# A change to a kernel

A Trainium2 kernel in Tile. Each change is traced through the code before it is run; then its result is given, and at the end why.

## The inputs

From the reference program:

~~~python
D_MODEL = 1024
BATCH = 1
SEQ = 512
DEPTH = 2
GRID_W = 64
CTX_LEN = 256
N_MIXERS = 2
HGRN_HEAD_DIM = 128
HGRN_HEADS = D_MODEL // HGRN_HEAD_DIM
CHUNK = 64
CONV_WIDTH = 3
D_FF = 4 * D_MODEL
N_REC_LAYERS = (DEPTH + N_MIXERS - 1) // N_MIXERS
N_CONV_LAYERS = DEPTH // N_MIXERS
EPS = 1e-6
kernel_name = 'hybrid_hgrn2_shortconv_dit'
_first_inputs = setup_inputs
_narrow_inputs = setup_inputs
_drawn_inputs = setup_inputs
def setup_inputs(seed: int = 0) -> dict:
    key = jax.random.key(seed)
    ks = jax.random.split(key, 19)
    nrm = jax.random.normal
    f32 = jnp.float32
    d = D_MODEL
    return {
        'x': nrm(ks[0], (BATCH, SEQ, d), f32),
        'c': nrm(ks[1], (BATCH, d), f32),
        'ctx': nrm(ks[2], (BATCH, CTX_LEN, d), f32),
        'c_ctx': nrm(ks[3], (d,), f32),
        'ada_w': nrm(ks[4], (DEPTH, d, 6 * d), f32) * (0.5 * d ** -0.5),
        'ada_b': 0.02 * nrm(ks[5], (DEPTH, 6 * d), f32),
        'norm1': 1.0 + 0.02 * nrm(ks[6], (DEPTH, d), f32),
        'norm2': 1.0 + 0.02 * nrm(ks[7], (DEPTH, d), f32),
        'norm_f': 1.0 + 0.02 * nrm(ks[8], (d,), f32),
        'mlp_w1': nrm(ks[9], (DEPTH, d, D_FF), f32) * d ** -0.5,
        'mlp_w2': nrm(ks[10], (DEPTH, D_FF, d), f32) * D_FF ** -0.5,
        'hgrn_w_in': nrm(ks[11], (N_REC_LAYERS, d, 5 * d), f32) * d ** -0.5,
        'hgrn_lb': nrm(ks[12], (2, N_REC_LAYERS, d), f32),
        'hgrn_gnorm': 1.0 + 0.02 * nrm(ks[13], (N_REC_LAYERS, d), f32),
        'hgrn_w_out': nrm(ks[14], (N_REC_LAYERS, d, d), f32) * d ** -0.5,
        'conv_w_in': nrm(ks[15], (N_CONV_LAYERS, d, 3 * d), f32) * d ** -0.5,
        'conv_w': nrm(ks[16], (N_CONV_LAYERS, CONV_WIDTH, d), f32) * CONV_WIDTH ** -0.5,
        'conv_b': 0.02 * nrm(ks[17], (N_CONV_LAYERS, d), f32),
        'conv_w_out': nrm(ks[18], (N_CONV_LAYERS, d, d), f32) * d ** -0.5,
    }
def setup_inputs(seed=0):
    import zlib
    import numpy as np
    out = dict(_first_inputs(seed))
    spreads = {}
    factors = {}
    for name, (base, spread) in spreads.items():
        noise = np.random.default_rng([zlib.crc32(name.encode()), seed]).standard_normal(out[name].shape)
        drawn = base * np.exp(spread * noise) if base else spread * noise
        out[name] = __import__('jax').numpy.asarray(drawn.astype(out[name].dtype))
    for name, factor in factors.items():
        out[name] = (out[name] * factor).astype(out[name].dtype)
    return out
def setup_inputs(seed=0):
    out = dict(_narrow_inputs(seed))
    wider = {'ctx': 12.0,
     'c_ctx': 12.0,
     'norm1': 5.23,
     'norm2': 4.9,
     'norm_f': 3.4,
     'hgrn_gnorm': 12.0,
     'conv_b': 11.34}
    for name, times in wider.items():
        mean = out[name].mean()
        out[name] = (mean + times * (out[name] - mean)).astype(out[name].dtype)
    return out
def setup_inputs(seed=0):
    import zlib
    import numpy as np
    out = dict(_drawn_inputs(seed))
    spreads = {}
    factors = {}
    for name, (base, spread) in spreads.items():
        noise = np.random.default_rng([zlib.crc32(name.encode()), seed]).standard_normal(out[name].shape)
        drawn = base * np.exp(spread * noise) if base else spread * noise
        out[name] = __import__('jax').numpy.asarray(drawn.astype(out[name].dtype))
    for name, factor in factors.items():
        out[name] = (out[name] * factor).astype(out[name].dtype)
    return out
~~~

## The kernel

This version passes the check below. Parts that the changes do not touch are left out, as marked.

~~~python
from contextlib import ExitStack
import concourse.bass as bass
import concourse.tile as tile
from concourse import mybir
from concourse.masks import make_identity
from concourse._compat import with_exitstack
F32 = mybir.dt.float32
F32R = mybir.dt.float32r
U8 = mybir.dt.uint8
AF = mybir.ActivationFunctionType
ALU = mybir.AluOpType
PSUM = bass.MemoryType.PSUM
DRAM = bass.MemoryType.DRAM
NOSYNC = mybir.DependencyInfo(mybir.DependencyClass.NoSync, mybir.DependencyReason.DATA)
P = 128
D = 1024
KT = D // P
KH = KT // 2
SEQ = 512
CTX = 256
DFF = 4096
GRID_W = 64
EPS = 1e-6
HEADS = 8
CB = 256
QS = 2.0 ** -60
HALVES = ((0, 256), (256, 512))
FULL = ((0, 512),)
LOGEXP = "natural_log_exp_and_others"
@with_exitstack
def dit_kernel(ctx, tc, x, c, ctx_in, c_ctx, ada_w, ada_b, norm1, norm2, norm_f, mlp_w1, mlp_w2,
               hgrn_w_in, hgrn_lb, hgrn_gnorm, hgrn_w_out, conv_w_in, conv_w, conv_b, conv_w_out, out):
    nc = tc.nc
    const = ctx.enter_context(tc.tile_pool(name="const", bufs=1))
    act = ctx.enter_context(tc.tile_pool(name="act", bufs=KT))
    tmp = ctx.enter_context(tc.tile_pool(name="tmp", bufs=2))
    rawp = ctx.enter_context(tc.tile_pool(name="rawp", bufs=4))
    dram = ctx.enter_context(tc.tile_pool(name="dram", bufs=4, space=DRAM))
    ps_mm = ctx.enter_context(tc.tile_pool(name="ps_mm", bufs=4, space=PSUM))
    ps_st = ExitStack()
    ps_g = ps_st.enter_context(tc.tile_pool(name="ps_g", bufs=2, space=PSUM))
    ps_a = ps_st.enter_context(tc.tile_pool(name="ps_a", bufs=2, space=PSUM))
    hgs = ExitStack()
    was = ExitStack()
    wpool = [was.enter_context(tc.tile_pool(name="wa", bufs=3, side="right"))]
    hcp = hgs.enter_context(tc.tile_pool(name="hcp", bufs=KT))
    sts = ExitStack()
    st = sts.enter_context(tc.tile_pool(name="st", bufs=1))
    def mm_tile(name):
        return ps_mm.tile([P, 512], F32, tag="mm", name=name)
    def a_tile(name):
        return ps_a.tile([P, 512], F32, tag="a", name=name)
    def g_tile(name):
        return ps_g.tile([P, 512], F32, tag="g", name=name)
    def sm_tile(name):
        return ps_sm.tile([P, 512], F32, tag="sm", name=name)
    class Tables:
        def __init__(self):
            self.prev, self.cur = [], []
        def add(self, ins):
            for p in self.prev:
                tc.add_manual_dep(ins.ins, p.ins.name, NOSYNC, reason="table order")
            self.cur.append(ins)
        def switch(self, table=None):
            if self.cur:
                self.prev, self.cur = self.cur, []
            if table is not None:
                self.add(nc.scalar.preload_act_table_set(table))
                self.prev, self.cur = self.cur, []
    tables = Tables()
    weight_dma = [None]
    def dma_w(dst, src):
        ins = nc.sync.dma_start(dst, src)
        if weight_dma[0] is not None:
            tc.add_manual_dep(ins.ins, weight_dma[0].ins.name, NOSYNC, reason="load order")
        return ins
    def dma_next(dst, src):
        weight_dma[0] = dma_w(dst, src)
    def act_fn(*a, **k):
        ins = nc.scalar.activation(*a, **k)
        tables.add(ins)
        return ins
    NT, NCT = SEQ // P, CTX // P
    rowsA = st.tile([P, P], F32, name="rowsA")
    rowsB = st.tile([P, P], F32, name="rowsB")
# ... lines 86 to 90 left out
    c_raw = st.tile([P, 2, KT], F32, name="c_raw")
    dma_next(c_raw[:, 0, :], c.rearrange("o (p j) -> p (o j)", j=KT))
    dma_next(c_raw[:, 1, :], c_ctx.rearrange("(p j) -> p j", j=KT))
    def ada_chunk(k):
        halves = []
        for h in range(2):
            t = st.tile([P, KH, CB], F32, tag="raw0", name=f"adaw{k}_{h}", bufs=5)
            for v in range(2):
                dma_next(t[:, :, v * P:(v + 1) * P], ada_w[0][:, v * D + k * P:v * D + (k + 1) * P]
                         .rearrange("(p j) c -> p j c", j=KT)[:, h * KH:(h + 1) * KH, :])
            halves.append(t)
        return halves
    ada_raw, ada_parts, ada_ps = {0: ada_chunk(0)}, {}, {}
    xt = [st.tile([P, D], F32, tag="xt", name=f"xt{t}", bufs=4) for t in range(NT)]
    for t in range(NT):
        dma_next(xt[t], x[0, t * P:(t + 1) * P, :])
    VA = {}
    na = 0
    later_rows = []
    for nm, ap in (("norm1", n1),
# ... lines 111 to 116 left out
        n = ap.shape[0]
        later_rows.append((rowsA[na:na + n, :], ap))
        VA[nm] = na
        na += n
    ident = const.tile([P, P], F32, name="ident")
    make_identity(nc, ident)
    ones = const.tile([P, P], F32, name="ones")
    nc.gpsimd.memset(ones, 1.0)
    one1 = ones[:, 0:1]
    one_r = const.tile([P, 1], F32R, name="one_r")
    nc.vector.tensor_copy(one_r, one1)
    sel = const.tile([4, 2], F32, name="sel")
    nc.vector.tensor_tensor(out=sel, in0=ident[0:4, 0:2], in1=ident[0:4, 2:4], op=ALU.add)
    eps_t = const.tile([P, 1], F32, name="eps_t")
    nc.gpsimd.memset(eps_t, EPS)
    mz = const.tile([P, SEQ + 1], F32, name="mz")
# ... lines 133 to 137 left out
    for d in range(2):
        mf = st.tile([P, P], F32, name=f"mf{d}")
# ... lines 140 to 143 left out
        mu = const.tile([P, 4, P], U8, name=f"mu{d}")
        nc.vector.tensor_copy(mu, mf.unsqueeze(1).broadcast_to([P, 4, P]))
        pm.append(mu)
    scm = []
    for i in range(2):
        t = const.tile([P, 4, P], F32, name=f"scm{i}")
        nc.gpsimd.memset(t, 0.0)
        scm.append(t)
    cs = const.tile([P, KT, 2], F32, name="cs")
    cs_r = st.tile([P, KT, 4], F32R, name="cs_r")
# ... lines 154 to 159 left out
    xT = [const.tile([P, SEQ], F32, name=f"xT{k}") for k in range(KT)]
    pins = {}
    def pin(*names):
        for a, b in zip(names, names[1:]):
            tc.add_manual_dep(pins[b].ins, pins[a].ins.name, NOSYNC, reason="order")
    def rsqrt(v, w, name, n, pool=None):
        if pool is None:
            y0 = tmp.tile([P, 512], F32, tag="y0", name=f"y0_{name}", bufs=2)[:, 0:w]
            t0 = tmp.tile([P, 512], F32, tag="nt", name=f"nt_{name}", bufs=3)[:, 0:w]
        else:
            y0 = pool.tile([P, w], F32, tag="ry", name=f"y0_{name}", bufs=2)
            t0 = pool.tile([P, w], F32, tag="rt", name=f"nt_{name}", bufs=2)
        act_fn(y0, v, AF.Ln, bias=eps_t, scale=1.0 / n)
        pins["exp"] = act_fn(y0, y0, AF.Exp, scale=-0.5)
        nc.vector.tensor_scalar(out=t0, in0=v, scalar1=-0.5 / n, scalar2=-0.5 * EPS, op0=ALU.mult, op1=ALU.add)
        nc.vector.tensor_tensor(out=t0, in0=t0, in1=y0, op=ALU.mult)
        nc.vector.tensor_tensor(out=t0, in0=t0, in1=y0, op=ALU.mult)
        pins["y0"] = nc.vector.scalar_tensor_tensor(out=y0, in0=t0, scalar=1.5, in1=y0, op0=ALU.add, op1=ALU.mult)
        return y0
    def split(t, c0, c1, shift, hi, lo, eng=nc.vector):
        if shift is None:
            nc.scalar.copy(hi[:, c0:c1], t)
            eng.tensor_tensor(out=lo[:, c0:c1], in0=t, in1=hi[:, c0:c1], op=ALU.subtract)
        else:
            i0 = nc.scalar.activation(hi[:, c0:c1], t, AF.Identity, bias=shift)
            i1 = nc.vector.scalar_tensor_tensor(out=lo[:, c0:c1], in0=t, scalar=shift, in1=hi[:, c0:c1],
                                           op0=ALU.add, op1=ALU.subtract)
            return i0, i1
    def h_pair(name, pool=None):
        pool = act if pool is None else pool
        return (pool.tile([P, SEQ], F32R, tag="h_hi", name=f"{name}_hi"),
                pool.tile([P, SEQ], F32R, tag="h_lo", name=f"{name}_lo"))
    ss = st.tile([P, NT + NCT], F32, name="ss")
    def rstd_rows(tiles, o):
        for i, t in enumerate(tiles):
            sq = st.tile([P, D], F32, tag="sqst", name="sqst", bufs=1)
            nc.scalar.activation(sq, t, AF.Square, accum_out=ss[:, o + i:o + i + 1])
        n = len(tiles)
        r = rsqrt(ss[:, o:o + n], n, f"st{o}", D, st)
        ps = a_tile(f"rb{o}")
        for i in range(n):
            nc.tensor.matmul(ps[:, i * P:(i + 1) * P], lhsT=r[:, i:i + 1].broadcast_to([P, P]), rhs=ident,
                             start=True, stop=True)
        rb = st.tile([P, n * P], F32, name=f"rb{o}")
        pins["rb"] = nc.scalar.copy(rb, ps[:, 0:n * P])
        return rb
    n_first = [0]
    def split_first(raw, name):
        hi = st.tile([P, KH, CB], F32R, tag="s_hi", name=f"hi_{name}", bufs=3)
        lo = st.tile([P, KH, CB], F32R, tag="s_lo", name=f"lo_{name}", bufs=3)
        i0 = nc.scalar.copy(hi, raw)
        n_first[0] += 1
        eng = nc.gpsimd if n_first[0] == 2 else nc.vector
        i1 = eng.tensor_tensor(out=lo, in0=raw, in1=hi, op=ALU.subtract)
        pins[name + "_hi"], pins[name + "_lo"] = i0, i1
        return hi, lo
    def first_parts(k):
        raws = ada_raw.get(k) or ada_chunk(k)
        with tc.high_priority():
            ada_parts[k] = [part for h in range(2) for part in split_first(raws[h], f"adst{k}_{h}")]
    def first_rows(k):
        ps = ada_ps[k] = a_tile(f"adst{k}")
        parts = ada_parts.pop(k)
        for i, part in enumerate(parts):
            for j in range(KH):
                nc.tensor.matmul(ps[0:4, 0:CB], lhsT=cs_r[:, i // 2 * KH + j, :], rhs=part[:, j, :],
                                 start=(i + j == 0), stop=(i == len(parts) - 1 and j == KH - 1))
    def transposed(ps, k, tiles):
        for i, t in enumerate(tiles):
            nc.tensor.transpose(ps[:, i * P:(i + 1) * P], t[:, k * P:(k + 1) * P], ident)
        return ps[:, 0:len(tiles) * P]
    colsA = const.tile([P, P], F32, name="colsA")
    colsB = const.tile([P, P], F32, name="colsB")
    vps = a_tile("vps")
    nc.tensor.transpose(vps[:, 0:nb + KT], rowsB[0:nb + KT, :], ident[0:nb + KT, 0:nb + KT])
    nc.vector.tensor_copy(colsB[:, 0:nb + KT], vps[:, 0:nb + KT])
    cols1 = colsB[:, nb:nb + KT]
# ... lines 237 to 240 left out
    for k in range(KT):
        ps = transposed(g_tile("tr") if k in (4, 5) else mm_tile("tr"), k, xt)
        pins[f"xT{k}"] = (nc.scalar.copy if k % 2 == 0 else nc.vector.tensor_copy)(xT[k], ps)
    def vecA(nm, i=0, n=KT):
        o = VA[nm] + i * KT
        return colsA[:, o:o + n]
    def split_half(raw, name, early=False, eng=nc.vector):
        with tc.high_priority():
            hi, lo = [st.tile([P, KH, CB], F32R, tag="xt", name=f"{n}_{name}", bufs=4) if early else
                      wpool[0].tile([P, KH, CB], F32R, tag=n, name=f"{n}_{name}") for n in ("whi", "wlo")]
            pins[name] = nc.scalar.copy(hi, raw)
            eng.tensor_tensor(out=lo, in0=raw, in1=hi, op=ALU.subtract)
        return hi, lo
    def load_half(name, *srcs, **kw):
        raw = rawp.tile([P, KH, CB], F32, tag="raw", name=f"raw_{name}")
        w = CB // len(srcs)
        for i, src in enumerate(srcs):
            dma_next(raw[:, :, i * w:(i + 1) * w], src.rearrange("(k p) c -> p k c", p=P))
        return split_half(raw, name, **kw)
    def load_block(name, *srcs, **kw):
        return [load_half(f"{name}_{h}", *(s[h * KH * P:(h + 1) * KH * P, :] for s in srcs), **kw) for h in range(2)]
    def mm_part(ps, w, ms, rhs, ks, c0, c1, first, last):
        whi, wlo = w
        for k in ks:
            kk = k % KH
            nc.tensor.matmul(ps, lhsT=whi[:, kk, ms], rhs=rhs[k][0][:, c0:c1], start=(k == first), stop=False)
            nc.tensor.matmul(ps, lhsT=whi[:, kk, ms], rhs=rhs[k][1][:, c0:c1], start=False, stop=False)
        for k in ks:
            kk = k % KH
            ins = nc.tensor.matmul(ps, lhsT=wlo[:, kk, ms], rhs=rhs[k][0][:, c0:c1], start=False, stop=(k == last))
        return ins
    def mslice(mi):
        return slice(mi * P, (mi + 1) * P)
    def block_products(w, rhs, consume, name, c0, c1, m=0):
        pss = [mm_tile(f"ps_{name}") for _ in range(2)]
        for h in range(2):
            for mi in range(2):
                mm_part(pss[mi][:, 0:c1 - c0], w[h], mslice(mi), rhs, range(h * KH, (h + 1) * KH), c0, c1, 0, KT - 1)
        for mi in range(2):
            consume(m + mi, pss[mi][:, 0:c1 - c0], c0, c1)
    def stage(srcs, rhs, consume, name, first=0, last=0, done=None):
        n = len(srcs)
        groups = ([list(range(first))] if first else []) + [[i] for i in range(first, n - last)] + \
            ([list(range(n - last, n))] if last else [])
        for gi, g in enumerate(groups):
            halved = (first > 1 and gi == 0) or (last and gi == len(groups) - 1)
            eng = nc.gpsimd if first and gi < 2 else nc.vector
            ws = [load_block(f"{name}{i}", srcs[i][0], eng=eng) for i in g]
            for (c0, c1) in (HALVES if halved else FULL):
                for w, i in zip(ws, g):
                    block_products(w, rhs, consume, f"{name}{i}", c0, c1, srcs[i][1])
                if last and gi == len(groups) - 1 and done is not None:
                    done(c0, c1)
            tick(len(g))
    ada_cols = {}
    ada_queue = []
    hold_ada = [True]
    ada_after = [None]
    ada_open = []
    def ada_unit(l, v, j, stt):
        raw = rawp.tile([P, 1, D], F32, tag="araw", name=f"ada_{l}_{v}_{j}", bufs=2)
        dma_w(raw, ada_w[l][:, v * D:(v + 1) * D].rearrange("(p j) c -> p j c", j=KT)[:, j:j + 1, :])
        if j == 0:
            stt["acc"] = tmp.tile([P, D], F32, tag="ada_acc", name=f"acc_{l}_{v}", bufs=1)
        acc = stt["acc"]
        if j == 0:
            ins = nc.vector.tensor_scalar(out=acc, in0=raw[:, 0, :], scalar1=cs[:, 0, 0:1], scalar2=None, op0=ALU.mult)
        else:
            ins = nc.vector.scalar_tensor_tensor(out=acc, in0=raw[:, 0, :], scalar=cs[:, j, 0:1], in1=acc,
                                                 op0=ALU.mult, op1=ALU.add)
        if ada_after[0] is not None:
            tc.add_manual_dep(ins.ins, ada_after[0].ins.name, NOSYNC, reason="order")
        if j == KT // 2:
            ada_finish(ins)
        if j < KT - 1:
            return
        hi = wpool[0].tile([P, KH, CB], F32R, tag="whi", name=f"ahi_{l}_{v}").rearrange("p k c -> p (k c)")
        lo = wpool[0].tile([P, KH, CB], F32R, tag="wlo", name=f"alo_{l}_{v}").rearrange("p k c -> p (k c)")
        nc.scalar.copy(hi, acc)
        nc.vector.tensor_tensor(out=lo, in0=acc, in1=hi, op=ALU.subtract)
        row = rawp.tile([P, 1, D], F32, tag="araw", name=f"row_{l}_{v}", bufs=2)[0:1, 0, :]
        for hf in range(2):
            ps = sm_tile(f"adaps_{l}_{v}_{hf}")
            cc = slice(hf * 512, (hf + 1) * 512)
            nc.tensor.matmul(ps[0:1, :], lhsT=one_r, rhs=hi[:, cc], start=True, stop=False)
            nc.tensor.matmul(ps[0:1, :], lhsT=one_r, rhs=lo[:, cc], start=False, stop=True)
            nc.scalar.copy(row[:, cc], ps[0:1, :])
        scr = dram.tile([1, D], F32, tag="ada_scr", name=f"scr_{l}_{v}")
        nc.gpsimd.dma_start(scr, row)
        col0 = const.tile([P, KT], F32, name=f"adar_{l}_{v}")
        nc.gpsimd.dma_start(col0, scr.rearrange("o (t f) -> f (o t)", f=P))
        ada_open.append((l, v, col0))
    def ada_finish(ins=None):
        while ada_open:
            l, v, col0 = ada_open.pop(0)
            col = const.tile([P, KT], F32, name=f"adac_{l}_{v}")
            first = nc.vector.tensor_tensor(out=col, in0=col0, in1=colsB[:, (l * 6 + v) * KT:(l * 6 + v + 1) * KT],
                                            op=ALU.add)
            if ins is not None:
                tc.add_manual_dep(first.ins, ins.ins.name, NOSYNC, reason="order")
            if v in (1, 4):
                nc.vector.scalar_tensor_tensor(out=col, in0=col, scalar=1.0,
                                               in1=vecA("norm1" if v == 1 else "norm2", l), op0=ALU.add, op1=ALU.mult)
            ada_cols[(l, v)] = col
    def ada_col(l, v):
        if (l, v) not in ada_cols:
            ada_finish()
        return ada_cols[(l, v)]
    def ada_plan(l, vs):
        for v in vs:
            stt = {}
            for j in range(KT):
                ada_queue.append((l, v, j, stt))
    def tick(n=1):
        for _ in range(2 * n):
            if ada_queue and not hold_ada[0]:
                ada_unit(*ada_queue.pop(0))
    h0 = [h_pair(f"h0_{k}") for k in range(KT)]
    hc = [(hcp.tile([P, CTX], F32R, tag="hc_hi", name=f"hc_hi{k}"),
           hcp.tile([P, CTX], F32R, tag="hc_lo", name=f"hc_lo{k}")) for k in range(KT)]
    modc = const.tile([P, 2, KT, 2], F32, name="modc")
    def modulate0(src, r, k, vi, dst):
        n = src.shape[-1]
        t = tmp.tile([P, SEQ], F32, tag="nt", name="mt0", bufs=3)[:, 0:n]
        pins[f"mt{k}"] = nc.vector.scalar_tensor_tensor(out=t, in0=src, scalar=modc[:, 1, k, vi:vi + 1], in1=r,
                                                       op0=ALU.mult, op1=ALU.mult)
        pins[f"hi{k}"], pins[f"lo{k}"] = split(t, 0, n, modc[:, 0, k, vi:vi + 1], *dst)
    def first_vectors(k):
        ps = ada_ps.pop(k)
        rows = st.tile([4, CB], F32, tag="arow", name=f"arow{k}", bufs=2)
        nc.scalar.copy(rows, ps[0:4, 0:CB])
        ps2 = ps[:, CB:]
        for v in range(2):
            nc.tensor.matmul(ps2[:, 2 * v:2 * v + 2], lhsT=rows[:, v * P:(v + 1) * P], rhs=sel, start=True, stop=True)
        dst = modc[:, :, k, :]
        nc.vector.tensor_tensor(out=dst, in0=ps2[:, 0:4].rearrange("p (v q) -> p v q", v=2),
# ... lines 377 to 381 left out
    def wcols(part, hp):
        return W0[:, part * D + hp * CB:part * D + (hp + 1) * CB]
    def fcols(hd):
        return [W0[:, d * D + hd * P:d * D + (hd + 1) * P] for d in range(2)]
    def rows_half(h, *srcs):
        return [s_[h * KH * P:(h + 1) * KH * P, :] for s_ in srcs]
    def context_products(pc, w):
        for d in range(2):
            for h in range(2):
                mm_part(pc[:, d * CTX:(d + 1) * CTX], w[h], mslice(d), hc, range(h * KH, (h + 1) * KH), 0, CTX, 0, KT - 1)
    first_src = {"q": [wcols(3, 0)], "f": fcols(0), "g": [wcols(4, 0)]}
    first_ps, first_w = {}, {b: [] for b in first_src}
    with tc.high_priority():
        first_vectors(0)
    def other_vectors():
        for dst, src in later_rows:
            dma_next(dst, src)
        vps = a_tile("vpsA")
        nc.tensor.transpose(vps[:, 0:na], rowsA[0:na, :], ident[0:na, 0:na])
        nc.vector.tensor_copy(colsA[:, 0:na], vps[:, 0:na])
        lb_x = vecA("lb", 0, 16)
        lb_e = st.tile([P, 16], F32, name="lb_e")
        lb_s = st.tile([P, 16], F32, name="lb_s")
        lb_m = st.tile([P, 16], F32, name="lb_m")
        lb = const.tile([P, 16], F32, name="lb")
        lb1 = const.tile([P, 16], F32, name="lb1")
        lb1n = const.tile([P, 16], F32, name="lb1n")
        lbig = const.tile([P, 16], F32, name="lbig")
# ... lines 410 to 418 left out
        gnq = const.tile([P, KT], F32, name="gnq")
        nc.vector.tensor_scalar(out=gnq, in0=vecA("gnorm"), scalar1=1.0 / QS, scalar2=None, op0=ALU.mult)
        return lb, lb1, lb1n, lbig, gnq
    def first_half(b, h):
        first_w[b].append(load_half(f"{b}0_{h}", *rows_half(h, *first_src[b]), early=(b == "q" and h > 0),
                                    eng=nc.gpsimd if h == 0 else nc.vector))
    first_half("q", 0)
# ... lines 426 to 428 left out
    for k in range(KT):
        if k + 2 < KT:
            first_parts(k + 2)
        if k == 0:
            first_half("g", 0)
            pin("exp", "xT0", "q0_0", "rb", "adst1_0_hi", "hi0", "adst1_1_hi", "xT2", "f0_0", "g0_0", "xT4", "xT6")
            pin("y0", "xT1", "mt0", "adst1_0_lo", "lo0", "adst1_1_lo", "xT3", "xT5", "xT7")
        if k + 1 < KT:
            with tc.high_priority():
                first_vectors(k + 1)
        if k == 4:
            xc = [st.tile([P, D], F32, tag="xt", name=f"xc{t}", bufs=4) for t in range(NCT)]
# ... lines 441 to 444 left out
        if k == 6:
            with tc.high_priority():
                rb_c = rstd_rows(xc, NT)
                for kk in range(KT):
                    modulate0(transposed(a_tile("trc"), kk, xc), rb_c, kk, 1, hc[kk])
        for b in first_src:
            if k == KH:
                first_half(b, 1)
            for mi in range(2):
                if k == 0:
                    first_ps[(b, mi)] = g_tile(f"ps_g0_{mi}") if b == "g" else mm_tile(f"ps_{b}0_{mi}")
                mm_part(first_ps[(b, mi)], first_w[b][k // KH], mslice(mi), h0, (k,), 0, SEQ, 0, KT - 1)
        if k + 2 < KT:
# ... lines 458 to 467 left out
    ps_sm = ctx.enter_context(tc.tile_pool(name="ps_sm", bufs=3, space=PSUM, reuse_waits="tile"))
    ps_o = ctx.enter_context(tc.tile_pool(name="ps_o", bufs=1, space=PSUM, reuse_waits="tile"))
    tables.switch()
    hg = hgs.enter_context(tc.tile_pool(name="hg", bufs=2, reuse_waits="tile"))
    ada_plan(0, (2, 3, 4))
    yT = [hg.tile([P, SEQ], F32, tag="yT", name=f"yT{k}", bufs=HEADS) for k in range(HEADS)]
    def ht(tag, name, w=SEQ, bufs=2):
        return hg.tile([P, w], F32, tag=tag, name=name, bufs=bufs)
    def col(t, d, hd):
        return t[:, d * KT + hd:d * KT + hd + 1]
    def context_sigmoid(z, hd):
        kc = ht("kc", f"kc_{hd}", 2 * CTX, 1)
        act_fn(kc, z, AF.Sigmoid)
        return kc
    def logs(zs, hd):
# ... lines 483 to 486 left out
        R = {}
# ... lines 488 to 534 left out
            nc.vector.tensor_scalar(out=r["kk"], in0=r["kk"], scalar1=col(lb1n, d, hd), scalar2=col(lb1, d, hd),
                                    op0=ALU.mult, op1=ALU.add)
# ... lines 537 to 546 left out
        ps = sm_tile(f"ctr_{hd}")
# ... lines 548 to 560 left out
    def latent_sigmoid(z, d, hd):
        kk = ht("k", f"k_{hd}_{d}", SEQ, 3)
        act_fn(kk, z, AF.Sigmoid)
        zb = ht("de", f"zb_{hd}_{d}", SEQ, 4)
        nc.vector.tensor_scalar(out=zb, in0=z, scalar1=col(lbig, d, hd), scalar2=None, op0=ALU.add)
        return kk, zb
    def latent_ops(r, q, d, name):
        f = d
        kk, c_, d1, d3, e1, el = (r[n] for n in ("kk", "c", "d1", "d3", "e1", "el"))
# ... lines 570 to 587 left out
    def scores(o, d, hd):
        ps = sm_tile(f"sc_{hd}_{d}")
        f = d
        for n in range(4):
            s = slice(n * P, (n + 1) * P)
            nc.tensor.matmul(ps[:, s], lhsT=o["kt"][:, s], rhs=o["qt"][:, s], start=True, stop=True)
            nc.tensor.matmul(ps[64 * f:64 * f + 64, n * P + 64 * (1 - f):n * P + 64 * (1 - f) + 64],
                             lhsT=o["kl"][:, n * 64:n * 64 + 64], rhs=o["ql"][:, n * 64:n * 64 + 64],
                             start=True, stop=True)
        nc.vector.copy_predicated(scm[d], pm[d], ps.rearrange("p (n t) -> p n t", t=P))
    def states(o, d, s0, v, name):
        order = list(range(4) if d == 0 else range(3, -1, -1))
        ps = sm_tile(f"ktr_{name}")
        for i, n in enumerate(order[:3]):
            nc.tensor.transpose(ps[:, i * P:(i + 1) * P], o["kp"][:, n * P:(n + 1) * P], ident)
        kT = ht("kT", f"kT_{name}", 4 * P, 2)
        nc.scalar.copy(kT[:, 0:3 * P], ps[:, 0:3 * P])
        ps2 = sm_tile(f"kv_{name}")
        for i, n in enumerate(order[:3]):
            nc.tensor.matmul(ps2[:, i * P:(i + 1) * P], lhsT=kT[:, i * P:(i + 1) * P], rhs=v[:, n, :],
                             start=True, stop=True)
        S = {order[0]: s0}
        for i, n in enumerate(order[:3]):
            s = ht("S", f"S_{name}_{i}", P, 6)
            nc.vector.scalar_tensor_tensor(out=s, in0=S[n], scalar=o["e128"][:, n:n + 1], in1=ps2[:, i * P:(i + 1) * P],
                                           op0=ALU.mult, op1=ALU.add)
            S[order[i + 1]] = s
        return S
    def recurrence(hd, ops, s0, v):
        S = []
        for d in range(2):
            S.append(states(ops[d], d, s0[d], v, f"{hd}_{d}"))
            scores(ops[d], d, hd)
        scs = tmp.tile([P, SEQ], F32, tag="nt", name=f"scs_{hd}", bufs=3)
        nc.vector.tensor_tensor(out=scs.rearrange("p (n t) -> p n t", t=P), in0=scm[0], in1=scm[1], op=ALU.add)
        po = ps_o.tile([P, SEQ], F32, tag="o", name=f"po{hd}")
        for n in range(4):
            s = slice(n * P, (n + 1) * P)
            nc.tensor.matmul(po[:, s], lhsT=S[0][n], rhs=ops[0]["qp"][:, s], start=True, stop=False)
            nc.tensor.matmul(po[:, s], lhsT=S[1][n], rhs=ops[1]["qp"][:, s], start=False, stop=False)
            nc.tensor.matmul(po[:, s], lhsT=v[:, n, :], rhs=scs[:, s], start=False, stop=True)
        osq = tmp.tile([P, SEQ], F32, tag="nt", name=f"osq_{hd}", bufs=3)
        nc.scalar.activation(osq, po, AF.Square, scale=1.0 / QS)
        nc.scalar.copy(yT[hd], po)
        pr = ps_o.tile([P, SEQ], F32, tag="o", name=f"oms_{hd}")
        nc.tensor.matmul(pr, lhsT=ones, rhs=osq, start=True, stop=True)
        return pr
    def readout(hd, pr, gate):
        r = rsqrt(pr, SEQ, f"o{hd}", P)
        y = yT[hd]
        nc.vector.scalar_tensor_tensor(out=y, in0=y, scalar=gnq[:, hd:hd + 1], in1=r, op0=ALU.mult, op1=ALU.mult)
        nc.gpsimd.tensor_tensor(out=y, in0=y, in1=gate, op=ALU.mult)
    def silu_part(part, hp, qg):
        def f(m, ps, c0, c1):
            s = ht("qg", f"qg{part}_{hp}_{m}", SEQ, 4)
            act_fn(s, ps, AF.Sigmoid)
            nc.vector.scalar_tensor_tensor(out=s, in0=s, scalar=QS if part == 3 else 1.0, in1=ps,
                                           op0=ALU.mult, op1=ALU.mult)
            qg[(part, m)] = s
        return f
    def forget_products(hp, mi):
        hd = 2 * hp + mi
        zs = {}
        if hd == 0:
# ... lines 652 to 654 left out
        else:
            w = load_block(f"f{hd}", *fcols(hd))
            block_products(w, h0, lambda d, ps, c0, c1: zs.__setitem__(d, (ps, latent_sigmoid(ps, d, hd))),
                           f"fl{hd}", 0, SEQ)
            pc = mm_tile(f"ps_fc{hd}")
# ... lines 660 to 662 left out
    def value_products(hp):
        wv = load_block(f"v{hp}", wcols(2, hp))
        vl = hg.tile([P, 4, CB], F32, tag="vl", name=f"vl{hp}", bufs=1)
        vc = hg.tile([P, 2, CB], F32, tag="vc", name=f"vc{hp}", bufs=1)
        jobs = [(hc, vc, 0), (hc, vc, 1), (h0, vl, 0), (h0, vl, 1), (h0, vl, 2), (h0, vl, 3)]
        for j0 in (0, 2, 4):
            pss = [mm_tile("psv") for _ in range(2)]
            for h in range(2):
                whi, wlo = wv[h]
                for (src, dst, t), ps in zip(jobs[j0:j0 + 2], pss):
                    tk = slice(t * P, (t + 1) * P)
                    for kk in range(KH):
                        k = h * KH + kk
                        nc.tensor.matmul(ps[:, 0:CB], lhsT=src[k][0][:, tk], rhs=whi[:, kk, :], start=(k == 0), stop=False)
                        nc.tensor.matmul(ps[:, 0:CB], lhsT=src[k][0][:, tk], rhs=wlo[:, kk, :], start=False, stop=False)
                        nc.tensor.matmul(ps[:, 0:CB], lhsT=src[k][1][:, tk], rhs=whi[:, kk, :], start=False,
                                         stop=(k == KT - 1))
            for (src, dst, t), ps in zip(jobs[j0:j0 + 2], pss):
                nc.scalar.copy(dst[:, t, :], ps[:, 0:CB])
        return vl, vc
    y2 = []
    def y_split(hd, eng=nc.vector):
        pr = h_pair(f"y_{hd}")
        split(yT[hd], 0, SEQ, None, *pr, eng)
        y2.append(pr)
    late = []
    for hp in range(4):
        hold_ada[0] = hp == 0
        qg = {}
        if hp == 0:
            for part, b in ((3, "q"), (4, "g")):
                for mi in range(2):
                    silu_part(part, 0, qg)(mi, first_ps[(b, mi)], 0, SEQ)
        else:
            block_products(load_block(f"p3_{hp}", wcols(3, hp)), h0, silu_part(3, hp, qg), f"p3_{hp}", 0, SEQ)
            tick()
        zA = forget_products(hp, 0)
        tick()
        tables.switch(LOGEXP)
        A, B = 2 * hp, 2 * hp + 1
# ... lines 703 to 718 left out
        if hp > 0:
            tables.switch()
            block_products(load_block(f"p4_{hp}", wcols(4, hp)), h0, silu_part(4, hp, qg), f"p4_{hp}", 0, SEQ)
            tick()
            tables.switch(LOGEXP)
# ... lines 724 to 727 left out
        prB = recurrence(B, oB, s0, vl[:, :, P:])
        late = [lambda B=B, prB=prB, g=qg[(4, 1)]: readout(B, prB, g)]
        if hp < 3:
            tables.switch()
    for f in late:
        f()
    tick(len(ada_queue))
    ada_finish()
    for hd in range(KH, HEADS):
        y_split(hd)
    def col_blocks(w, r0=0):
        return [(w[r0:r0 + D, i * CB:(i + 1) * CB], 2 * i) for i in range(D // CB)]
    class Residual:
        def __init__(self, gate, name, norm=True):
            self.gate, self.name, self.norm, self.post = gate, name, norm, None
            if norm:
                self.acc = ssp.tile([P, SEQ], F32, tag="ss_acc", name=f"ss_{name}")
        def __call__(self, m, ps, c0, c1):
            nc.vector.scalar_tensor_tensor(out=xT[m][:, c0:c1], in0=ps, scalar=ada_col(*self.gate)[:, m:m + 1],
                                           in1=xT[m][:, c0:c1], op0=ALU.mult, op1=ALU.add)
            if not self.norm:
                return
            if m == 0:
                nc.scalar.activation(self.acc[:, c0:c1], xT[m][:, c0:c1], AF.Square)
            else:
                sq = tmp.tile([P, SEQ], F32, tag="nt", name=f"sq_{self.name}", bufs=3)
                nc.scalar.activation(sq[:, c0:c1], xT[m][:, c0:c1], AF.Square)
                if self.post is not None and m == KT - 1:
                    self.sq = sq
                else:
                    nc.vector.tensor_tensor(out=self.acc[:, c0:c1], in0=self.acc[:, c0:c1], in1=sq[:, c0:c1], op=ALU.add)
            if self.post is not None:
                self.post(m, c0, c1)
        def rstd(self, c0, c1):
            ps = sm_tile(f"ms_{self.name}")
            nc.tensor.matmul(ps[:, 0:c1 - c0], lhsT=ones, rhs=self.acc[:, c0:c1], start=True, stop=True)
            return rsqrt(ps[:, 0:c1 - c0], c1 - c0, self.name, D)
        def modulate(self, l, va, vs, pool=None):
            self.h = []
            def f(c0, c1):
                a, sh = ada_col(l, va), ada_col(l, vs)
                with tc.high_priority():
                    r = self.rstd(c0, c1)
                    for k in range(KT):
                        if c0 == 0:
                            self.h.append(h_pair(f"h_{self.name}{k}", pool if k >= KH else None))
                        t = tmp.tile([P, SEQ], F32, tag="nt", name=f"mt_{self.name}", bufs=3)[:, 0:c1 - c0]
                        nc.vector.scalar_tensor_tensor(out=t, in0=xT[k][:, c0:c1], scalar=a[:, k:k + 1], in1=r,
                                                       op0=ALU.mult, op1=ALU.mult)
                        ada_after[0] = split(t, c0, c1, sh[:, k:k + 1], *self.h[k])[1]
            return f
    hgs.close()
    wb = ctx.enter_context(tc.tile_pool(name="wb", bufs=5, reuse_waits="tile"))
    ssp = ctx.enter_context(tc.tile_pool(name="ssp", bufs=1, reuse_waits="tile"))
    hx = ctx.enter_context(tc.tile_pool(name="hx", bufs=KH, reuse_waits="tile"))
    res = Residual((0, 2), "a0h", norm=False)
    for i in range(4):
        w = load_half(f"woa{i}", hgrn_w_out[0][0:KH * P, i * CB:(i + 1) * CB])
        for mi in range(2):
            ps = mm_tile(f"ps_woa{i}")
            pins[f"woa{i}{mi}"] = mm_part(ps, w, mslice(mi), y2, range(KH), 0, SEQ, 0, KH - 1)
            res(2 * i + mi, ps, 0, SEQ)
    pin("woa01", "ctr7")
    res = Residual((0, 2), "a0")
    done = res.modulate(0, 4, 3, hx)
    for g in ((0,), (1,), (2, 3)):
        ws = [load_half(f"wob{i}", hgrn_w_out[0][KH * P:, i * CB:(i + 1) * CB]) for i in g]
        for (c0, c1) in (HALVES if len(g) > 1 else FULL):
            for i, w in zip(g, ws):
                for mi in range(2):
                    ps = mm_tile(f"ps_wob{i}")[:, 0:c1 - c0]
                    mm_part(ps, w, mslice(mi), y2, range(KH, KT), c0, c1, KH, KT - 1)
                    res(2 * i + mi, ps, c0, c1)
            if len(g) > 1:
                done(c0, c1)
    h1 = res.h
    wpool[0] = wb
    was.close()
    up = ctx.enter_context(tc.tile_pool(name="up", bufs=10, reuse_waits="tile"))
    def u_pair(name):
        return (up.tile([P, SEQ], F32R, tag="u_hi", name=f"{name}_hi"), up.tile([P, SEQ], F32R, tag="u_lo", name=f"{name}_lo"))
    def mlp(l, h, then):
        res = None
        for g in range(4):
            u = [u_pair(f"u{l}_{g}_{k}") for k in range(KT)]
            def hidden(m, ps, c0, c1):
                r = up.tile([P, SEQ], F32, tag="mr", name="mr", bufs=3)
                r = r[:, 0:c1 - c0]
                nc.scalar.activation(r, ps, AF.Relu)
                nc.scalar.activation(u[m][0][:, c0:c1], r, AF.Square)
                nc.vector.tensor_tensor(out=r, in0=r, in1=r, op=ALU.mult)
                nc.vector.tensor_tensor(out=u[m][1][:, c0:c1], in0=r, in1=u[m][0][:, c0:c1], op=ALU.subtract)
            stage([(mlp_w1[l][:, g * D + i * CB:g * D + (i + 1) * CB], 2 * i) for i in range(4)], h, hidden,
                  f"w1_{l}_{g}_", 2 if g == 0 else 0, 0)
            last = g == 3
            res = Residual((l, 5), f"m{l}_{g}", norm=last)
            stage(col_blocks(mlp_w2[l], g * D), u, res, f"w2_{l}_{g}_", 0, 2 if last else 0, then(res) if last else None)
        return res
    ada_plan(0, (5,))
    ada_plan(1, (1, 0, 2, 4, 3, 5))
    h2 = mlp(0, h1, lambda res: res.modulate(1, 1, 0)).h
    uc = [u_pair(f"uc_{k}") for k in range(KT)]
    hold = {}
    def conv_consume(which):
        def f(m, ps, c0, c1):
            if which == "c":
                if (m, "c") not in hold:
                    hold[(m, "c")] = hx.tile([P, SEQ], F32, tag="h_hi", name=f"cc{m}")
                nc.scalar.copy(hold[(m, "c")][:, c0:c1], ps)
            elif which == "x":
                cc = hold[(m, "c")]
                nc.vector.tensor_tensor(out=cc[:, c0:c1], in0=cc[:, c0:c1], in1=ps, op=ALU.mult)
                if c1 < SEQ:
                    return
                y = hx.tile([P, SEQ], F32, tag="h_lo", name=f"cy{m}")
                nc.vector.tensor_scalar(out=y, in0=cc, scalar1=vecA("conv_w", 1)[:, m:m + 1],
                                        scalar2=vecA("conv_b")[:, m:m + 1], op0=ALU.mult, op1=ALU.add)
                z3 = cc.rearrange("p (r t) -> p r t", t=GRID_W)
                y3 = y.rearrange("p (r t) -> p r t", t=GRID_W)
                nc.vector.scalar_tensor_tensor(out=y3[:, :, 1:], in0=z3[:, :, :-1], scalar=vecA("conv_w", 0)[:, m:m + 1],
                                               in1=y3[:, :, 1:], op0=ALU.mult, op1=ALU.add)
                nc.vector.scalar_tensor_tensor(out=y3[:, :, :-1], in0=z3[:, :, 1:], scalar=vecA("conv_w", 2)[:, m:m + 1],
                                               in1=y3[:, :, :-1], op0=ALU.mult, op1=ALU.add)
                hold[(m, "y")] = y
            else:
                y = hold[(m, "y")]
                nc.vector.tensor_tensor(out=y[:, c0:c1], in0=y[:, c0:c1], in1=ps, op=ALU.mult)
                split(y[:, c0:c1], c0, c1, None, *uc[m])
        return f
    Wc = conv_w_in[0]
    for fp in range(4):
        blk = lambda part: (Wc[:, part * D + fp * CB:part * D + (fp + 1) * CB], 2 * fp)
        if fp == 0:
            ws = [load_block(f"cvf{p_}", blk(p_)[0], eng=nc.gpsimd) for p_ in (1, 2)]
            for (c0, c1) in HALVES:
                for w, kind in zip(ws, ("c", "x")):
                    block_products(w, h2, conv_consume(kind), f"cvf{kind}", c0, c1, 0)
            tick(2)
        else:
            stage([blk(1)], h2, conv_consume("c"), f"cvc{fp}")
            stage([blk(2)], h2, conv_consume("x"), f"cvx{fp}")
        stage([blk(0)], h2, conv_consume("b"), f"cvb{fp}", 1 if fp == 0 else 0)
    tick(len(ada_queue))
    ada_finish()
    res = Residual((1, 2), "a1")
    stage(col_blocks(conv_w_out[0]), uc, res, "cwo", 0, 2, res.modulate(1, 4, 3))
    fin = ctx.enter_context(tc.tile_pool(name="fin", bufs=2, reuse_waits="tile"))
    def final(res):
        xf = [hx.tile([P, SEQ], F32, tag="h_hi" if k % 2 else "h_lo", name=f"xf{k}") for k in range(KT)]
        def scaled(m, c0, c1):
            nc.scalar.activation(xf[m][:, c0:c1], xT[m][:, c0:c1], AF.Copy, scale=vecA("norm_f")[:, m:m + 1])
        res.post = scaled
        def f(c0, c1):
            with tc.high_priority():
                pts, rs = {}, {}
                for hf in range(2):
                    for t in range(2):
                        tk = slice(c0 + t * P, c0 + (t + 1) * P)
                        ps = sm_tile(f"pt{hf}") if hf == 0 else mm_tile(f"pt{hf}")
                        for k in range(KH):
                            nc.tensor.transpose(ps[:, k * P:(k + 1) * P], xf[hf * KH + k][:, tk], ident)
                        pts[(t, hf)] = ps
                pr = ps_o.tile([P, SEQ], F32, tag="o", name="msf")
                for t in range(2):
                    for i, part in enumerate((res.acc, res.sq)):
                        nc.tensor.matmul(pr[:, t:t + 1], lhsT=part[:, c0 + t * P:c0 + (t + 1) * P], rhs=one1,
                                         start=(i == 0), stop=(i == 1))
                r = rsqrt(pr[:, 0:2], 2, f"fin{c0}", D, fin)
                for t in range(2):
                    tk = slice(c0 + t * P, c0 + (t + 1) * P)
                    for hf in range(2):
                        ob = act.tile([P, SEQ], F32, tag="h_hi" if hf else "h_lo", name="ob")
                        if hf == 0:
                            nc.vector.tensor_scalar(out=ob, in0=pts[(t, hf)], scalar1=r[:, t:t + 1], scalar2=None, op0=ALU.mult)
                        else:
                            nc.scalar.activation(ob, pts[(t, hf)], AF.Copy, scale=r[:, t:t + 1])
                        nc.sync.dma_start(out[0, tk, hf * SEQ:(hf + 1) * SEQ], ob)
        return f
    mlp(1, res.h, final)
_INS = ['x', 'c', 'ctx', 'c_ctx', 'ada_w', 'ada_b', 'norm1', 'norm2', 'norm_f', 'mlp_w1', 'mlp_w2',
        'hgrn_w_in', 'hgrn_lb', 'hgrn_gnorm', 'hgrn_w_out', 'conv_w_in', 'conv_w', 'conv_b', 'conv_w_out']
_OUTS = [((1, 512, 1024), 'float32')]
def kernel(**inputs):
    import numpy as _np
    import concourse.bacc as _bacc
    import concourse.tile as _tile
    from concourse import mybir as _mybir
    from concourse.bass_utils import run_bass_kernel_spmd as _run
    nc = _bacc.Bacc("TRN2", target_bir_lowering=False, num_devices=1)
    arrays, args = {}, []
    for name in _INS:
        a = _np.ascontiguousarray(inputs[name])
        arrays[f"in_{name}_dram"] = a
        args.append(nc.dram_tensor(f"in_{name}_dram", a.shape, _mybir.dt.from_np(a.dtype), kind="ExternalInput").ap())
    for i, (shape, dtype) in enumerate(_OUTS):
        dt = _mybir.dt.from_np(_np.dtype(dtype))
        args.append(nc.dram_tensor(f"out_{i}_dram", shape, dt, kind="ExternalOutput").ap())
    with _tile.TileContext(nc) as tc:
        dit_kernel(tc, *args)
    r = _run(nc, [arrays], core_ids=[0])
    got = tuple(r.results[0][f"out_{i}_dram"] for i in range(len(_OUTS)))
    return got[0]
~~~

## The check

Each version is built for the chip and then run in the instruction-level simulator with its race detector on. The run must end, and the outputs must be finite and agree with the reference within bounds. A version can fail by a data race, a semaphore race, a deadlock, NaN or inf, wrong values, a read of memory that it has not written, or a refusal by the build. The simulator fills memory that was never written with NaN and refuses most reads of bytes that still belong to an earlier tile. Tile gives a tile its slot at its first write; tiles of one tag take their slots in the order in which the code first writes them, while other ready work may be reordered; a deadlock over slots is found when the kernel is built. The race detector takes semaphore waits and drains, with what follows from them, as order. Queue order serves between TensorE's matmuls and transposes, except in the row-tile case below; on another engine it does not order a compute instruction's write after an earlier compute instruction's read, whatever the distance. It also counts as data races, when nothing orders them, two engines on one PSUM bank and 32-partition quadrant, reads included; two matmuls from different row tiles of one tiling mode into one bank and quadrant; and two Pool instructions in which different Q7 cores both read or both write the same 16 partitions, the cores being counted from each operand's start partition. A wait on an engine's compute instruction covers its earlier compute instructions. Most reads of SBUF or PSUM bytes last written under another tensor's name are refused, padding included.

## Change 1, to the kernel above

~~~diff
--- before.py
+++ after.py
@@ -275,7 +275,8 @@
         pss = [mm_tile(f"ps_{name}") for _ in range(2)]
         for h in range(2):
             for mi in range(2):
-                mm_part(pss[mi][:, 0:c1 - c0], w[h], mslice(mi), rhs, range(h * KH, (h + 1) * KH), c0, c1, 0, KT - 1)
+                pins[f"block{h}{mi}"] = mm_part(pss[mi][:, 0:c1 - c0], w[h], mslice(mi), rhs,
+                                                range(h * KH, (h + 1) * KH), c0, c1, 0, KT - 1)
         for mi in range(2):
             consume(m + mi, pss[mi][:, 0:c1 - c0], c0, c1)
     def stage(srcs, rhs, consume, name, first=0, last=0, done=None):
@@ -289,6 +290,10 @@
             for (c0, c1) in (HALVES if halved else FULL):
                 for w, i in zip(ws, g):
                     block_products(w, rhs, consume, f"{name}{i}", c0, c1, srcs[i][1])
+                    if first > 1 and gi == 0 and c0 == 0 and i == 0:
+                        pin("block11", "ms256")
+                    if last and c0 > 0 and i == g[0] and "ms0" in pins:
+                        pin("block01", "ms0")
                 if last and gi == len(groups) - 1 and done is not None:
                     done(c0, c1)
             tick(len(g))
@@ -760,7 +765,7 @@
                 self.post(m, c0, c1)
         def rstd(self, c0, c1):
             ps = sm_tile(f"ms_{self.name}")
-            nc.tensor.matmul(ps[:, 0:c1 - c0], lhsT=ones, rhs=self.acc[:, c0:c1], start=True, stop=True)
+            pins[f"ms{c0}"] = nc.tensor.matmul(ps[:, 0:c1 - c0], lhsT=ones, rhs=self.acc[:, c0:c1], start=True, stop=True)
             return rsqrt(ps[:, 0:c1 - c0], c1 - c0, self.name, D)
         def modulate(self, l, va, vs, pool=None):
             self.h = []
@@ -796,11 +801,15 @@
             for i, w in zip(g, ws):
                 for mi in range(2):
                     ps = mm_tile(f"ps_wob{i}")[:, 0:c1 - c0]
-                    mm_part(ps, w, mslice(mi), y2, range(KH, KT), c0, c1, KH, KT - 1)
+                    ins = mm_part(ps, w, mslice(mi), y2, range(KH, KT), c0, c1, KH, KT - 1)
+                    if c0 > 0:
+                        pins.setdefault(f"wob{i}{mi}", ins)
                     res(2 * i + mi, ps, c0, c1)
             if len(g) > 1:
                 done(c0, c1)
+    pin("wob21", "ms0")
     h1 = res.h
+    del pins["ms0"]
     wpool[0] = wb
     was.close()
     up = ctx.enter_context(tc.tile_pool(name="up", bufs=10, reuse_waits="tile"))
@@ -862,6 +871,8 @@
             for (c0, c1) in HALVES:
                 for w, kind in zip(ws, ("c", "x")):
                     block_products(w, h2, conv_consume(kind), f"cvf{kind}", c0, c1, 0)
+                    if c0 == 0 and kind == "c":
+                        pin("block11", "ms256")
             tick(2)
         else:
             stage([blk(1)], h2, conv_consume("c"), f"cvc{fp}")
~~~

### Trace

1. The hunks in order:
- `block_products`: each `mm_part` result (the last matmul of the part) is stored as `pins["block{h}{mi}"]`. Nothing emitted changes. Tag "mm", 4 PSUM slots.
- `stage`: two pins. `pin("block11", "ms256")` applies for `first > 1`, gi 0, c0 0, i 0. `pin("block01", "ms0")` applies for `last`, c0 > 0, i == g[0], if "ms0" is a key.
- `rstd`: the ones-matmul into the "sm" tile is stored as `ms0` or `ms256`.
- `wob` loop: the last matmul of each part at c0 256 is stored as `wob{i}{mi}`. Then `pin("wob21", "ms0")`, and later `del pins["ms0"]`.
- conv, fp 0: `pin("block11", "ms256")` after the "c" block at c0 0.
No tile, shape, operand or semaphore is added. Only scheduling edges change.

2. Direction of an edge. `pin(a, b)` runs `tc.add_manual_dep(pins[b].ins, pins[a].ins.name, NOSYNC, ...)`, so b is ordered behind a. Here b is a matmul traced earlier than a. Is a backward edge legal? `pin("woa01", "ctr7")` and `"f0_0", "g0_0", "xT4"` already order earlier-traced instructions behind later ones. An edge is harmless as long as a does not itself need b. That is the test for each pin.

3. Missing names. `block_products` returns nothing but sets all four block keys before any pin reads them. `wob21` is set at g=(2,3), c0=256, i=2, mi=1. `ms0` is set in `done(0, 256)` of the same group. No KeyError there, and `del` finds its key.

4. `pin("wob21", "ms0")`. Does the c0=256 matmul of wob2 need ms0? It reads `y2[k][..][:, 256:512]` and weights already split, and writes an mm tile. The four c0=0 tiles hold the four slots. The c0=256 tiles for i=2 take the slots freed by `res(4, ...)` and `res(5, ...)` at c0=0, which read ps and xT and need no rstd. `a0` squares only feed `acc`. No path back to ms0. Closed.

5. `pin("block11", "ms256")` in the first w1 stage of `mlp(0)`. block11 reads `h1[k][..][:, 0:256]`, written by the splits of `done(0, 256)`, which follow ms0 and not ms256. Its mm tiles take the slots of wob2 at c0=256, freed by `res`. The raw tag has 4 slots and two blocks load 4 halves; the wb tags have 5 slots. "nt" and "y0" tiles of the second rsqrt are first written after those of the first, so the first half never waits for them. The columns 256:512 of h are disjoint from those read. No return path to ms256 appears in the printed lines.

6. `pin("block11", "ms256")` in conv fp 0. `ms256` is then the one from m0_3's `modulate(1, 1, 0)`; block11 is the "c" block on h2 columns 0:256. Same shape as step 5. In the first w1 stage of `mlp(1)`, ms256 is from `a1`, and block11 reads columns 0:256 of its h. Closed likewise.

7. `pin("block01", "ms0")`, taken per stage with a nonzero `last`. There are three: w2_0_3, cwo and w2_1_3.
- w2_0_3: groups [0], [1], [2,3]. At c0=0 the loop ends with `done(0, 256)`, which is `res.modulate(1, 1, 0)` and sets a fresh ms0. At c0=256, i=2, block01 is the h=0, mi=1 part of that stage. It reads u at columns 256:512 and takes an mm slot freed by the c0=0 residual. It does not need the fresh ms0. Fine.
- cwo: `done` is `res.modulate(1, 4, 3)`, so again a fresh ms0 (name `ms_a1`) is set at c0=0 and pinned behind block01 at c0=256 of cwo. block01 reads `uc`, produced before. Fine.

8. w2_1_3: `mlp(1, res.h, final)`, so `then(res)` is `final(res)`. Does its `f` set ms0? It computes `pr = ps_o.tile(...)`, matmuls with `rhs=one1`, and calls `rsqrt(pr[:, 0:2], 2, ...)` directly. It never calls `rstd`, so `pins["ms0"]` is not renewed.

9. Is the stale key removed first? The only `del pins["ms0"]` stands after the wob loop, before `mlp(0)`. After it, m0_3 and then a1 set the key again. In `mlp(1)` g=3, at c0=256, i=2, `"ms0" in pins` is true, and the value is the a1 matmul at c0=0.

10. Following that edge: a1's ms0 is ordered behind block01 of w2_1_3. What does block01 need? It multiplies `u` of g=3, l=1, written by `hidden` from mm tiles of the w1_1_3 products, whose rhs is `h = res.h` of a1. Each `h[k][:, 0:256]` is written by `split(t, ...)`, where t uses `r = self.rstd(0, 256)`, that is rsqrt of the tile ms0 writes. u at columns 256:512 depends on h columns 256:512, hence on the a1 rstd at c0=256. Does this reach ms0 as well?

11. It does. The w1_1_3 stage is unhalved (first=0, last=0, `FULL`), so each product reads `h[k][..][:, 0:512]` with one matmul, covering both halves. The chain is ms0(a1), Ln/Exp and the vector refinement, splits of h columns 0:256, w1_1_3 matmuls, `hidden`, u, block01 of w2_1_3, and by the new edge ms0(a1). That is a closed cycle, independent of schedule. A NoSync edge adds no semaphore, but it still orders the scheduler: ms0 never becomes ready, and everything behind it remains unscheduled.

12. Left-out lines concern context_states, logs, latent_ops, forget_products and similar; none redefines `ms0` handling in `rstd`, `stage`, `modulate` or `final`, which are printed whole.

13. Weighing. The pins for ms256, for wob21 and the first two uses of block01 are acyclic as far as the printed lines show. The third use of `pin("block01", "ms0")` ties the a1 statistic matmul behind the final down-projection that consumes its result. No race or value fault can come first, since the cycle is met while the build schedules. The forecast is a deadlock found at build.

Verdict before the run: it deadlocks (chance of passing: 3 in 100).

### Result

The version deadlocked.

~~~text
DeadlockException: Deadlock detected!
Tile whi_w1_1_0_2_1_9523 (needed by I-9525, InstTensorCopy from kernel.py::251) is waiting for a slot of tag 'whi' of pool 'wb' (bufs=5); all of that tag's slots are held by whi_w1_1_0_0_0_9253, whi_w1_1_0_0_1_9259, whi_w1_1_0_1_0_9265, whi_w1_1_0_1_1_9271, whi_w1_1_0_2_0_9517.
Tile raw_w2_1_0_0_1_9665 (needed by I-9666, InstDMACopy from kernel.py::73) is waiting for a slot of tag 'raw' of pool 'rawp' (bufs=4); all of that tag's slots are held by raw_w1_1_0_2_1_9521, raw_w1_1_0_3_0_9587, raw_w1_1_0_3_1_9593, raw_w2_1_0_0_0_9659.
If the tiles on a line above must be live at the same time, raise bufs= for their tag or give some of them another tag.
  line 936, in kernel: with _tile.TileContext(nc) as tc:
~~~

## Trying a fix

Steps 10 and 11 found it. `whi_w1_1_0_2_1` and `raw_w2_1_0_0_1` starve because the `w1_1_0` weights holding 'whi' wait for a1's `h`, hence for a1's `ms0`. The stale key pins that matmul behind `block01` of `w2_1_3`. A repair can retire the `ms0` key once used.

~~~diff
--- before.py
+++ after.py
@@ -295,4 +295,5 @@
                     if last and c0 > 0 and i == g[0] and "ms0" in pins:
                         pin("block01", "ms0")
+                        del pins["ms0"]
                 if last and gi == len(groups) - 1 and done is not None:
                     done(c0, c1)
~~~

`w2_0_3` and `cwo` each get a fresh `ms0` from `done(0, 256)`, pin it once and drop it. `final` never calls `rstd`, so `w2_1_3` finds no key and adds no edge; the cycle is gone. The first `del` after `wob` still finds its key. `ms256` is fresh at all three of its pins. The remaining risk is a fault later in `mlp(1)` that the deadlock hid, such as its `block11` edge, which has the same shape as the one in `mlp(0)`. Chance of passing: 90 in 100.

The patched version passed the check.

The run confirms that the `stage` pin with the reused key was the only fault the check could find; it was not run on a chip. The patch cures it and gives up nothing: the pins in `w2_0_3` and `cwo` stay, and `w2_1_3` had no fresh `ms0` to order, since `final` does not record its own statistic matmuls in `pins`. It does not prove the gain of any single pin. `ms256` is still never deleted, though each present use reads a fresh one.

## Why change 1 failed

The rule comes from the code and the build: a NoSync edge adds no semaphore but still orders the scheduler, so the instruction that must come first may not depend on the one held back. Before the change no manual edge touched the ones-matmul of `rstd`; it had to wait only for its data and its "sm" slot, and data dependencies cannot run backwards in the trace.

On a chip. The build stops while the instructions are being ordered, so no program exists and nothing reaches a chip.

The trace in hindsight. Steps 8 to 11 decided it, and they hold: `final` does not renew `ms0`, the only `del` comes before `m0_3` and `a1` set the key again, and unhalved `w1_1_3` closes the chain. Step 2's direction of `pin("woa01", "ctr7")` rests on left-out lines; `"g0_0"` before `"xT4"` is printed and carries the point. The trace did not forecast which slot tags the message would list. The patched version keeps every `ms256` pin, the one of `a1` included, and passed, which bears out the clearing in steps 5 and 6; its other `ms0` pins bear out steps 4 and 7.

To carry over. When a manual order edge takes its instruction from a shared dictionary inside a helper called for several layers, list which instruction the key holds at each call, above all at a call whose callback does not renew it. Then check that the instruction the edge puts first does not depend, through data, slots or other order edges, on the instruction held back.
